# A change to a kernel

A Trainium2 kernel in Tile for eight cores. Each change is traced through the code before it is run; then its result is given, and at the end why.

## The inputs

From the reference program:

~~~python
D_MODEL = 2048
BATCH = 1
SEQ = 256
DEPTH = 1
POOL_WINDOWS = (2, 4, 8, 16)
POOL_GROUPS = 4
POOL_GROUP_DIM = D_MODEL // 16
POOL_WIDTH = POOL_GROUPS * POOL_GROUP_DIM
SB_HEAD_DIM = 128
SB_HEADS = D_MODEL // 256
SB_WIDTH = SB_HEADS * SB_HEAD_DIM
SB_BLOCK = 128
GLA_HEADS = 4
GLA_DK = D_MODEL // 16
GLA_DV = D_MODEL // 16
GLA_KEY_WIDTH = GLA_HEADS * GLA_DK
GLA_WIDTH = GLA_HEADS * GLA_DV
GLA_RANK = 16
GLA_TAU = 16.0
GLA_CHUNK = 64
N_BRANCH = 3
D_FF = ((8 * D_MODEL // 3 + 255) // 256) * 256
RMS_EPS = 1e-6
IN_WIDTHS = (POOL_WIDTH, SB_WIDTH, SB_WIDTH, SB_WIDTH,
             GLA_KEY_WIDTH, GLA_KEY_WIDTH, GLA_WIDTH, GLA_WIDTH, GLA_RANK,
             N_BRANCH * D_MODEL)
IN_COLS = POOL_WIDTH + 3 * SB_WIDTH + 2 * GLA_KEY_WIDTH + 2 * GLA_WIDTH + GLA_RANK + N_BRANCH * D_MODEL
kernel_name = "hybrid_pool_stickbreak_gla_gated"
_first_inputs = setup_float32
_narrow_inputs = setup_float32
~~~

The reference program's inputs, by name, type and shape, before any split over the cores:

~~~text
x: bfloat16 [1, 256, 2048]
c: bfloat16 [1, 2048]
w_ada: bfloat16 [1, 2048, 12288]
b_ada: bfloat16 [1, 12288]
g_norm1: bfloat16 [1, 2048]
w_in: bfloat16 [1, 2048, 11792]
w_pool: bfloat16 [1, 4, 128, 128]
pool_scale: bfloat16 [1, 4, 128]
sb_q_gain: bfloat16 [1, 128]
sb_k_gain: bfloat16 [1, 128]
gla_w_a2: bfloat16 [1, 16, 512]
gla_b_a2: bfloat16 [1, 512]
gla_out_gain: bfloat16 [1, 128]
w_br_pool: bfloat16 [1, 512, 2048]
w_br_sb: bfloat16 [1, 1024, 2048]
w_br_gla: bfloat16 [1, 512, 2048]
w_out: bfloat16 [1, 2048, 2048]
g_norm2: bfloat16 [1, 2048]
w_ff_gate: bfloat16 [1, 2048, 5632]
w_ff_up: bfloat16 [1, 2048, 5632]
w_ff_down: bfloat16 [1, 5632, 2048]
~~~

## The kernel

This version passes the check below. Parts that the changes do not touch are left out, as marked.

~~~python
# ... lines 1 to 6 stand in the diff
AF = mybir.ActivationFunctionType
OP = mybir.AluOpType
P = 128
D = 2048
KT = 16
FF = 704
EPS = 1e-6
LEVELS = (64, 32, 16, 8, 4, 2, 1)
RSP = float(P ** -0.5)
def input_shard_spec():
    return {}
def _consts():
# ... lines 19 to 23 left out
    for h in LEVELS:
        first = (i // (2 * h)) * 2 * h
        right = (i - first) >= h
        sums.append(np.where(right, (j >= first + h) & (j <= i), (j > i) & (j < first + h)))
        masks.append((j // (2 * h) == i // (2 * h)) & ((j % (2 * h)) < h) & right)
# ... lines 29 to 37 left out
    par = np.zeros((8, P, 2), np.float32)
    par[1::2, :, 0] = 1
    par[0::2, :, 1] = 0.5 * RSP
    return cst, sb, pool.astype(ml_dtypes.bfloat16), par
def kernel(tc, ins, outs):
    nc = tc.nc
    out = outs[0][0]
    cst_np, sb_np, pool_np, par_np = _consts()
    cst_d = nc.inline_tensor(cst_np, name="cst_tab")
    sb_d = nc.inline_tensor(sb_np, name="sb_tab")
    pool_d = nc.inline_tensor(pool_np, name="pool_tab")
    par_d = nc.inline_tensor(par_np, name="par_tab")
    eye_d = nc.inline_tensor(np.eye(P, dtype=np.uint8), name="eye_tab")
# ... lines 51 to 57 stand in the diff
    last = []
    def after(a, b):
        tc.add_manual_dep(a.ins, b.ins.name,
                          mybir.DependencyInfo(mybir.DependencyClass.Sync, mybir.DependencyReason.DATA), reason="order")
    def wload(dst, src, depth=3, gate=None):
        i_ = nc.sync.dma_start(out=dst, in_=src)
        if gate is not None:
            after(i_, gate)
        elif len(last) >= depth:
            after(i_, last[-depth])
        last.append(i_)
        return i_
    def kload(dst, src, parts=2, gate=None):
        v = src.rearrange("(k p) c -> p k c", p=P)
        n = dst.shape[1] // parts
        for h in range(parts):
            wload(dst[:, h * n:(h + 1) * n, :], v[:, h * n:(h + 1) * n, :], gate=gate if h == 0 else None)
    with tc.sbuf_pool(name="w", bufs=1) as wp, tc.sbuf_pool(name="s", bufs=1) as sp, \
            tc.psum_pool(name="ps", bufs=8) as pp:
        def ps(name, shape=None, dt=F32):
            return pp.tile(shape or [P, 512], dt, name=name, tag="p", bufs=8)
        def w8(name, n=256):
            return wp.tile([P, KT, n], BF, name=name, tag="w8", bufs=6)
        stg = sp.tile([P, P], BF, name="stg")
# ... lines 82 to 87 stand in the diff
        nc.scalar.dma_start(out=wa_own[:], in_=w_in[bass.ds(spid * 256, 256), 5632:5648].rearrange("(c p) a -> p c a", p=P))
        dmy = sp.tile([P, 1], F32, name="dmy")
        dmo = sp.tile([P, 1], F32, name="dmo")
        nc.vector.memset(dmy[:], 0.0)
        def preload(f):
# ... lines 93 to 98 stand in the diff
        nc.gpsimd.dma_start(out=stg[35:36, :], in_=ins["gla_out_gain"][:, :])
        xt = []
        for t in range(2):
            xt_ = sp.tile([P, D], BF, name=f"x{t}", tag=f"e{t}")
            wload(xt_[:], x[t * P:(t + 1) * P, :])
            xt.append(xt_)
        bada = ins["b_ada"][0].rearrange("(j r c i) -> j r c i", j=6, r=8, c=2)
        nc.sync.dma_start(out=stg[16:28, :], in_=bada[:, bass.ds(pid, 1)].rearrange("j r c i -> j (r c) i"))
        nc.sync.dma_start(out=stg[28:30, :], in_=ins["g_norm1"][0, bass.ds(pid * 256, 256)].rearrange("(c i) -> c i", i=P))
        nc.sync.dma_start(out=stg[30:32, :], in_=ins["g_norm2"][0, bass.ds(pid * 256, 256)].rearrange("(c i) -> c i", i=P))
        wada = {}
        def load_ada(j):
            wada[j] = w8(f"wada{j}")
            kload(wada[j][:], w_ada[:, bass.ds(pid * 256 + j * D, 256)])
        load_ada(1)
        load_ada(0)
        mod = sp.tile([P, 12], F32, name="mod")
        m1f = sp.tile([P, 20], F32, name="m1")
        m1 = m1f[:].bitcast(BF)
# ... lines 118 to 124 stand in the diff
        mr = [sp.tile([P, 8, 2, P], BF, name=f"mr{t}") for t in range(2)]
        XW = (130, 129)
        xsf = [sp.tile([P, XW[t]], F32, name=f"xs{t}") for t in range(2)]
        xs = [b[:].bitcast(BF) for b in xsf]
        xrf = [sp.tile([P, 8, XW[t]], F32, name=f"xr{t}") for t in range(2)]
        xr = [b[:].bitcast(BF) for b in xrf]
        os_ = [sp.tile([P, 256], BF, name=f"os{t}") for t in range(2)]
        or_ = [mr[t][:].rearrange("p r c f -> p r (c f)") for t in range(2)]
        fr = [yr[t][:].rearrange("p r f -> p (r f)").rearrange("p (c r f) -> p c r f", c=2, r=8) for t in range(2)]
        wblk = {}
        def load_blk(name, off, width=P):
            if width == 256:
                wblk[name] = w8(name)
                kload(wblk[name][:], w_in[:, bass.ds(off, width)])
            else:
                wblk[name] = wp.tile([P, KT, width], BF, name=f"w_{name}", tag="w4", bufs=6)
                kload(wblk[name][:], w_in[:, bass.ds(off, width)])
        wA = wp.tile([P, KT, 144], BF, name="wA")
        kload(wA[:, :, 0:P], w_in[:, bass.ds(pg * 128 + par * 1024 + 3584, P)])
# ... lines 144 to 146 left out
        parc = sp.tile([P, 2], F32, name="parc")
        wa2 = sp.tile([16, P], BF, name="wa2")
        ba2 = sp.tile([1, P], BF, name="ba2")
        wpool = sp.tile([P, P], BF, name="wpool")
        nc.sync.dma_start(out=wa2[:], in_=ins["gla_w_a2"][0][:, bass.ds(pg * 128, 128)])
        nc.sync.dma_start(out=ba2[:], in_=ins["gla_b_a2"][:, bass.ds(pg * 128, 128)])
# ... lines 153 to 199 stand in the diff
        nc.vector.tensor_copy(out=ident[:], in_=eye8[:])
        ones = sp.tile([P, P], BF, name="ones")
        nc.vector.memset(ones[:], 1.0)
        mhalf = sp.tile([P, 2], F32, name="mhalf")
        nc.vector.memset(mhalf[:], -0.5)
        col = sp.tile([P, 40], F32, name="col")
        th = sp.tile([P, KT], F32, name="th")
        hc = sp.tile([P, KT], F32, name="hc")
        cT = sp.tile([P, KT], BF, name="cT")
        qgs = sp.tile([P, 1], F32, name="qgs")
        BAD, G1, G2, QG, KG, PSC, OG = 16, 28, 30, 32, 33, 34, 35
        def small():
            pst = ps("pst", [P, P], BF)
            nc.tensor.transpose(pst[:], stg[:], identb[:])
            nc.vector.tensor_copy(out=col[:], in_=pst[:, 0:40])
            nc.scalar.activation(th[:], col[:, 0:16], AF.Tanh, scale=0.5)
            nc.vector.tensor_scalar(out=hc[:], in0=col[:, 0:16], scalar1=0.5, scalar2=None, op0=OP.mult)
            nc.vector.scalar_tensor_tensor(out=cT[:], in0=th[:], scalar=1.0, in1=hc[:], op0=OP.add, op1=OP.mult)
            nc.vector.tensor_scalar(out=qgs[:], in0=col[:, QG:QG + 1], scalar1=RSP, scalar2=None, op0=OP.mult)
        def rsqrt_mean(buf):
            nc.gpsimd.tensor_tensor(out=buf, in0=buf, in1=mhalf[:, 0:buf.shape[-1]], op=OP.pow)
        def ada(j):
            for c in range(2):
                pm = ps("pm")
                for k in range(KT):
                    nc.tensor.matmul(pm[:, 0:1], wada[j][:, k, c * P:(c + 1) * P], cT[:, k:k + 1],
# ... lines 226 to 238 stand in the diff
            xnT = sp.tile([P, KT, 256], BF, name="xnT")
            for t in range(2):
                nc.scalar.activation(xns[t][:, 0:1024], xt[t][:, 0:1024], AF.Square, accum_out=ss[:, t, 0:1])
                nc.vector.scalar_tensor_tensor(out=xns[t][:, 1024:D], in0=xt[t][:, 1024:D], scalar=1.0, in1=xt[t][:, 1024:D],
                                               op0=OP.mult, op1=OP.mult, accum_out=ss[:, t, 1:2])
                r_ = rs1[:, t:t + 1]
                nc.gpsimd.tensor_tensor(out=r_, in0=ss[:, t, 0:1], in1=ss[:, t, 1:2], op=OP.add)
                nc.gpsimd.tensor_scalar(out=r_, in0=r_, scalar1=1.0 / D, scalar2=EPS, op0=OP.mult, op1=OP.add)
                rsqrt_mean(r_)
            for t in range(2):
                nc.vector.tensor_scalar(out=xns[t][:], in0=xt[t][:], scalar1=rs1[:, t:t + 1], scalar2=None, op0=OP.mult)
            small()
            for t in range(2):
                for q in range(2):
                    pt = ps("ptx", [P, 8, P], BF)
                    for i in range(8):
                        k = q * 8 + i
                        nc.tensor.transpose(pt[:, i, :], xns[t][:, k * P:(k + 1) * P], identb[:])
                    dst = xnT[:, q * 8:q * 8 + 8, t * P:(t + 1) * P]
                    if q == 0:
                        nc.scalar.copy(out=dst, in_=pt[:])
                    else:
                        nc.vector.tensor_copy(out=dst, in_=pt[:])
            ada(1)
            nc.vector.scalar_tensor_tensor(out=m1f[:, 0:2], in0=mod[:, 2:4], scalar=1.0, in1=col[:, G1:G1 + 2], op0=OP.add, op1=OP.mult)
# ... lines 264 to 266 left out
            after(last[gB], m1w)
            bcast(m1rf[:], m1f[:], repeat="R p f -> S p R f")
            pwm = ps("pwm")
            for _ in range(7):
                nc.tensor.matmul(pwm[:], identb[:], xnT[:, 0:2, :].rearrange("p k t -> p (k t)"), start=True, stop=True)
            nc.vector.tensor_copy(out=wA[:, :, P:144].rearrange("p (r c) a -> p r c a", c=2), in_=m1r[:, :, 8:40].rearrange("p r (c a) -> p r c a", c=2))
            hT = sp.tile([P, KT, 256], BF, name="hT")
            who = "DADDADDADDADDADP"
            for k in range(KT):
                r, c = divmod(k, 2)
                sc, sh = m1rf[:, r, c:c + 1], m1rf[:, r, 2 + c:3 + c]
                if who[k] == "A":
                    nc.scalar.activation(hT[:, k, :], xnT[:, k, :], AF.Identity, scale=sc, bias=sh)
                else:
                    e_ = nc.vector if who[k] == "D" else nc.gpsimd
                    e_.tensor_scalar(out=hT[:, k, :], in0=xnT[:, k, :], scalar1=sc, scalar2=sh, op0=OP.mult, op1=OP.add)
# ... lines 283 to 299 stand in the diff
                    nc.tensor.matmul(pA[t][:, 0:144], hT[:, k, t * P:(t + 1) * P], wA[:, k, :], start=(k == 0), stop=(k == KT - 1))
            lo = sp.tile([P, 2, 16], BF, name="lo")
            for t in range(2):
# ... lines 303 to 324 stand in the diff
                nc.tensor.matmul(o, lowT[:, t * P:(t + 1) * P], wa2[:], start=True, stop=False)
                nc.tensor.matmul(o, ones[0:1, :], ba2[:], start=False, stop=True)
# ... lines 327 to 357 stand in the diff
                for h in range(2):
                    pS = ps("pS")
                    for i in range(4):
                        l = 4 * h + i
                        dst = pS[:, i * P:(i + 1) * P]
                        if l < 7:
                            nc.tensor.matmul(dst, ke[:, t, o + l, :], qe[:, t, o + l, :], start=True, stop=True)
                        else:
# ... lines 366 to 404 stand in the diff
            spz = sp.tile([P, 384], F32, name="spz", tag="m15", bufs=2)
            lb = sp.tile([P, 384], F32, name="lb", tag="m15", bufs=2)
# ... lines 407 to 483 stand in the diff
                    nc.tensor.transpose(pto[:, c, t * P:(t + 1) * P], xo[:, t, c * P:(c + 1) * P], identb[:])
            xx = sp.tile([P, 4, 256], F32, name="xx", tag="e0")
            xoT, x1T = xx[:, 0:2], xx[:, 2:4]
            nc.vector.tensor_copy(out=xoT, in_=pto[:])
            def br(t):
                tok = slice(t * P, (t + 1) * P)
                for c in range(2):
                    pb = ps("pb")
# ... lines 492 to 494 left out
                    for b, lst in srcs:
                        for n, (wk, r, j) in enumerate(lst):
                            nc.tensor.matmul(pb[:, b * P:(b + 1) * P], wbr[:, wk, cs], yr[j][:, r, tok], start=(n == 0), stop=(n == len(lst) - 1))
                    mg = sp.tile([P, 3, P], F32, name="mg", tag="m15", bufs=2)
                    nc.vector.scalar_tensor_tensor(out=mg[:], in0=gt[:, c, :, tok], scalar=1.0, in1=pb[:, 0:384].rearrange("p (b t) -> p b t", b=3),
                                                   op0=OP.add, op1=OP.mult)
                    nc.vector.tensor_tensor(out=mg[:, 0], in0=mg[:, 0], in1=mg[:, 1], op=OP.add)
                    w_ = nc.vector.tensor_tensor(out=ms[t][:, c, :], in0=mg[:, 0], in1=mg[:, 2], op=OP.add)
                if t == 1:
                    after(gates[0], w_)
                bcast(mr[t][:], ms[t][:], repeat="R p c f -> S p R c f")
# ... lines 506 to 513 left out
            def wo(t, c):
                tok = slice(t * P, (t + 1) * P)
                aw_ = AW[t]
                po = ps("po")
                for k in range(KT):
                    r, cc_ = divmod(k, 2)
                    nc.tensor.matmul(po[:, 0:P], wout[:, k, c * P:(c + 1) * P], mr[t][:, r, cc_, :], start=(k == 0), stop=(k == KT - 1))
                nc.vector.scalar_tensor_tensor(out=x1T[:, c, tok], in0=po[:, 0:P], scalar=gah[:, c:c + 1], in1=xoT[:, c, tok], op0=OP.mult, op1=OP.add)
                nc.scalar.activation(sx2[t][:, c], x1T[:, c, tok], AF.Square)
                nc.vector.tensor_scalar(out=xs[t][:, c * aw_:c * aw_ + P], in0=x1T[:, c, tok], scalar1=v2[:, c:c + 1], scalar2=None, op0=OP.mult)
            def wo_send(t):
                aw_ = AW[t]
                pq = ps("pq")
# ... lines 527 to 529 left out
                if t == 1:
                    after(gates[1], w_)
                bcast(xrf[t][:], xsf[t][:], repeat="R p f -> S p R f")
# ... lines 533 to 535 left out
            nc.vector.scalar_tensor_tensor(out=v2[:], in0=mod[:, 8:10], scalar=1.0, in1=col[:, G2:G2 + 2], op0=OP.add, op1=OP.mult)
            ada(2)
            nc.vector.tensor_scalar(out=gah[:], in0=mod[:, 4:6], scalar1=0.5, scalar2=None, op0=OP.mult)
# ... lines 539 to 547 left out
            def col_bcast(dst, src):
                cb = sp.tile([P, P], F32, name="cb", bufs=2)
                nc.vector.tensor_copy(out=cb[:], in_=src.to_broadcast([P, P]))
                pc = ps("pc")
                nc.tensor.matmul(pc[:, 0:P], cb[:], ident[:], start=True, stop=True)
                nc.vector.tensor_copy(out=dst, in_=pc[:, 0:P])
# ... lines 554 to 556 left out
            def rs2(t):
                s8 = sp.tile([P, 1], F32, name="s8", bufs=2)
                nc.vector.reduce_sum(out=s8[:], in_=xrf[t][:, :, AW[t]:AW[t] + 1].rearrange("p r o -> p (r o)"), axis=mybir.AxisListType.X)
                nc.gpsimd.tensor_scalar(out=s8[:], in0=s8[:], scalar1=1.0 / D, scalar2=EPS, op0=OP.mult, op1=OP.add)
                rsqrt_mean(s8[:])
                return s8
            def ffmm(t, lhs):
                p_ = ps("pf")
# ... lines 565 to 587 left out
            def up_post(t, m, p_):
                a0 = 64 if m == 0 else 0
# ... lines 590 to 594 left out
                nc.vector.scalar_tensor_tensor(out=act[t][0:P - a0, m, :], in0=tu[a0:P], scalar=sh, in1=SL[t][a0:P, m, :], op0=OP.add, op1=OP.mult)
            def down(t, c):
                for q in range(2):
                    pd = ps("pd")
                    for i in range(4):
                        s = 4 * q + i
                        for m in range(6):
                            kk = P
                            nc.tensor.matmul(pd[:, i * P:(i + 1) * P], wd[m][0:kk, s * 256 + c * P:s * 256 + c * P + P], act[t][0:kk, m, :],
                                             start=(m == 0), stop=(m == 5))
                    dst = fs[t][:, c, 4 * q:4 * q + 4, :].rearrange("p s t -> p (s t)")
                    if q:
                        w_ = nc.scalar.copy(out=dst, in_=pd[:])
                    else:
                        nc.vector.tensor_copy(out=dst, in_=pd[:])
                bcast(fr[t][:, c], fs[t][:, c], rearrange="R p S c -> S p R c")
                return w_
            def fin(t):
                pf = ps("pfin")
                for c in range(2):
                    if t == 1 and c == 1:
                        pw = ps("pw2")
                        for _ in range(20):
                            nc.tensor.matmul(pw[:, 0:256], identb[:], identb[:].unsqueeze(1).to_broadcast([P, 2, P]), start=True, stop=True)
                    for r in range(8):
                        nc.tensor.matmul(pf[:, c * P:(c + 1) * P], fr[t][:, c, r, :], identb[:], start=(r == 0), stop=(r == 7))
                tmp = sp.tile([P, 256], F32, name="tmp", tag="k1", bufs=2)
                nc.vector.tensor_tensor(out=tmp[:], in0=pf[:, 0:256], in1=ga2b, op=OP.mult)
                nc.vector.tensor_tensor(out=os_[t][:], in0=tmp[:], in1=x1n[:, t, :], op=OP.add)
                for h in range(t + 1):
                    q = slice(h * 64, h * 64 + 64) if t else slice(0, P)
                    bcast(or_[t][q], os_[t][q], repeat="R p f -> S p R f")
            def store(t):
                st = []
                for h in range(t + 1):
                    q = slice(h * 64, h * 64 + 64) if t else slice(0, P)
                    st.append(nc.sync.dma_start(out=out[t * P + q.start:t * P + q.stop, :], in_=or_[t][q].rearrange("p r c -> p (r c)")))
                return st
            def resid():
                for t in range(2):
                    pt = ps("px1")
                    for c in range(2):
                        nc.tensor.transpose(pt[:, c * P:(c + 1) * P], x1T[:, c, t * P:(t + 1) * P], ident[:])
# ... lines 638 to 640 left out
            p_ = [gate_mm(0, j) for j in range(2)]
            col_bcast(rsb[0], rs2(0)[:])
            for j in range(2):
                gate_post(0, j, p_[j])
            s81 = rs2(1)
            p_ = [gate_mm(1, 0)]
            col_bcast(rsb[1], s81[:])
            p_.append(gate_mm(1, 1))
            for j in range(2):
                gate_post(1, j, p_[j])
# ... lines 651 to 666 left out
            down(1, 0)
            fin(0)
            lastw = down(1, 1)
            after(store(0)[0], lastw)
            fin(1)
# ... lines 672 to 682 stand in the diff
~~~

## The check

Each version is built for the chip and then run in the instruction-level simulator with its race detector on. The run must end, and the outputs must be finite and agree with the reference within bounds. A version can fail by a data race, a semaphore race, a deadlock, NaN or inf, wrong values, a read of memory that it has not written, or a refusal by the build. The simulator fills memory that was never written with NaN and refuses most reads of bytes that still belong to an earlier tile. Tile gives a tile its slot at its first write; tiles of one tag take their slots in the order in which the code first writes them, while other ready work may be reordered; a deadlock over slots is found when the kernel is built. The race detector takes semaphore waits and drains, with what follows from them, as order. Queue order serves between TensorE's matmuls and transposes, except in the row-tile case below; on another engine it does not order a compute instruction's write after an earlier compute instruction's read, whatever the distance. It also counts as data races, when nothing orders them, two engines on one PSUM bank and 32-partition quadrant, reads included; two matmuls from different row tiles of one tiling mode into one bank and quadrant; and two Pool instructions in which different Q7 cores both read or both write the same 16 partitions, the cores being counted from each operand's start partition. A wait on an engine's compute instruction covers its earlier compute instructions. Most reads of SBUF or PSUM bytes last written under another tensor's name are refused, padding included.

## Change 1, to the kernel above

~~~diff
--- before.py
+++ after.py
@@ -1,6 +1,7 @@
 import numpy as np
 import ml_dtypes
 from concourse import mybir, bass
+import concourse.replica_groups as rg
 BF = mybir.dt.bfloat16
 F32 = mybir.dt.float32
 U8 = mybir.dt.uint8
@@ -51,7 +52,8 @@
     pid = nc.sync.partition_id()
     par = pid % 2
     pg = pid // 2
-    vpid = nc.vector.partition_id()
+    vpar = nc.vector.partition_id() % 2
+    tpar = nc.tensor.partition_id() % 2
     w_in = ins["w_in"][0]
     w_ada = ins["w_ada"][0]
     x = ins["x"][0]
@@ -82,6 +84,7 @@
         nc.vector.memset(stg[:], 0.0)
         eye8 = sp.tile([P, P], U8, name="eye8")
         spid = nc.scalar.partition_id()
+        spar = spid % 2
         nc.scalar.dma_start(out=eye8[:], in_=eye_d[:, :])
         nc.scalar.dma_start(out=stg[0:16, :], in_=ins["c"][0].rearrange("(k i) -> k i", i=P))
         wa_own = sp.tile([P, 2, 16], BF, name="wa_own")
@@ -93,6 +96,7 @@
             nc.scalar.activation(dmo[:], dmy[:], f)
         preload(AF.Tanh)
         gpid = nc.gpsimd.partition_id()
+        gpar = gpid % 2
         nc.gpsimd.dma_start(out=stg[32:33, :], in_=ins["sb_q_gain"][:, :])
         nc.gpsimd.dma_start(out=stg[33:34, :], in_=ins["sb_k_gain"][:, :])
         nc.gpsimd.dma_start(out=stg[34:35, :], in_=ins["pool_scale"][0, bass.ds(gpid // 2, 1), :])
@@ -118,7 +122,11 @@
         m1rf = sp.tile([P, 8, 20], F32, name="m1r")
         m1r = m1rf[:].bitcast(BF)
         vs = sp.tile([P, 256], BF, name="vs")
-        vr = sp.tile([P, 8, 256], BF, name="vr")
+        vg = sp.tile([P, 256], BF, name="vg")
+        qk = sp.tile([P, 2, 256], F32, name="qk", tag="k1")
+        snd = sp.tile([P, 256], F32, name="snd", tag="k1b")
+        vn = sp.tile([P, 2, 256], BF, name="vn")
+        snv = sp.tile([P, 256], BF, name="snv")
         ys = [sp.tile([P, 256], BF, name=f"ys{i}") for i in range(2)]
         yr = [sp.tile([P, 8, 256], BF, name=f"yr{i}") for i in range(2)]
         ms = [sp.tile([P, 2, P], BF, name=f"ms{t}") for t in range(2)]
@@ -153,47 +161,16 @@
         nc.sync.dma_start(out=parc[:], in_=par_d[bass.ds(pid, 1)].rearrange("g s t -> (g s) t"))
         gB = len(last)
         wload(cst8[:], cst_d[:, :])
+        load_blk("X", pg * 256 + par * 1024 + 512, 256)
+        load_blk("C", pg * 128 + par * (pg * 128 - 2560) + 5120, 256)
         load_blk("B", pg * 128 + (1 - par) * 4096)
-        load_blk("Q", pid * 128 + 512)
         nc.sync.dma_start(out=sb8[:], in_=sb_d[:, :])
         nc.sync.dma_start(out=wpool[:], in_=ins["w_pool"][0][bass.ds(pg, 1)].rearrange("g c d -> (g c) d"))
         nc.sync.dma_start(out=pmat[:], in_=pool_d[bass.ds(pg, 1)].rearrange("g s t -> (g s) t"))
-        load_blk("K", pid * 128 + 1536)
-        load_blk("V", pid * 128 + 2560)
-        load_blk("R", pg * 128 + 5120)
         xo = sp.tile([P, 2, 256], BF, name="xo")
         wload(xo[:], x[:, bass.ds(pid * 256, 256)].rearrange("(t p) c -> p t c", p=P))
-        for j in range(3):
+        for j in range(2):
             load_blk(f"G{j}", pid * 256 + (5648 + j * D), 256)
-        wbr = w8("wbr")
-        csl = bass.ds(pid * 256, 256)
-        kload(wbr[:, 0:8, :], ins["w_br_sb"][0][:, csl], parts=1)
-        kload(wbr[:, 8:12, :], ins["w_br_gla"][0][:, csl], parts=1)
-        kload(wbr[:, 12:16, :], ins["w_br_pool"][0][:, csl], parts=1)
-        wout = w8("wout")
-        kload(wout[:], ins["w_out"][0][:, csl])
-        for j in (4, 2, 3):
-            load_ada(j)
-        gates = []
-        wg = w8("wg")
-        gates.append(len(last))
-        kload(wg[:], ins["w_ff_gate"][0][:, bass.ds(pid * FF, 256)])
-        wl = wp.tile([P, KT, 896], BF, name="wl")
-        gates.append(len(last))
-        kload(wl[:, :, 0:448], ins["w_ff_gate"][0][:, bass.ds(pid * FF + 256, 448)], parts=4)
-        kload(wl[:, :, 448:896], ins["w_ff_up"][0][:, bass.ds(pid * FF, 448)], parts=4)
-        wu = w8("wu")
-        kload(wu[:], ins["w_ff_up"][0][:, bass.ds(pid * FF + 448, 256)])
-        gates = [last[i] for i in gates]
-        wd = []
-        for i in range(6):
-            t_ = wp.tile([P, D], BF, name=f"wd{i}", tag="w4", bufs=6)
-            wd.append(t_)
-            n, o = (64, 0) if i == 0 else (P, i * P - 64)
-            if i == 0:
-                nc.gpsimd.memset(t_[64:P, :], 0.0)
-            wload(t_[0:n, :], ins["w_ff_down"][0][bass.ds(pid * FF + o, n), :])
-        load_ada(5)
         ident = sp.tile([P, P], F32, name="ident")
         identb = sp.tile([P, P], BF, name="identb")
         nc.vector.tensor_copy(out=identb[:], in_=eye8[:])
@@ -226,13 +203,22 @@
                                      start=(k == 0), stop=(k == KT - 1))
                 i = 2 * j + c
                 nc.vector.tensor_tensor(out=mod[:, i:i + 1], in0=pm[:, 0:1], in1=col[:, BAD + i:BAD + i + 1], op=OP.add)
-        shared = [m1rf[:], vr[:]] + [b[:] for b in yr + mr + xrf]
-        with tc.collective(replica_groups=[list(range(8))], shared_outs=shared, sems=15) as cc:
+        shared = [m1rf[:], vg[:], qk[:, 1], vn[:, 1]] + [b[:] for b in yr + mr + xrf]
+        with tc.collective(replica_groups=[list(range(8))], shared_outs=shared, sems=16) as cc:
             sems = list(cc.sems)
             def bcast(dst, src, repeat=None, rearrange=None):
                 s = sems.pop()
                 inc = cc.remote_dma_broadcast_einops(dst, src, remote_sem=s, repeat=repeat, rearrange=rearrange)
                 cc.wait_inc(s, inc, acquire=[dst])
+            blks = [nc.cur_bb.bb]
+            def swap(dst, src):
+                s = sems.pop()
+                for arm in tc.SwitchCoreId([mybir.EngineType.Pool], n=128):
+                    me = arm.pa
+                    m = rg.get_dma_mask_from_physical(me.rid * 8 + me.pnc, me.rid * 8 + (me.pnc ^ 1))
+                    cc.remote_dma(dst, src, remote_sem=s, pid=me.pnc ^ 1, routing_id=me.rid, dma_engine_mask=m)
+                blks.append(nc.cur_bb.bb)
+                cc.wait_inc(s, bin(m).count("1"), acquire=[dst])
             ss = sp.tile([P, 2, 2], F32, name="ss")
             xns = [sp.tile([P, D], BF, name=f"xn{t}", tag=f"e{2 + t}") for t in range(2)]
             rs1 = sp.tile([P, 2], F32, name="rs1")
@@ -283,17 +269,32 @@
             cst = sp.tile([P, 17 * P], BF, name="cst")
             nc.gpsimd.tensor_copy(out=cst[:, 0:9 * P], in_=cst8[:, 0:9 * P])
             preload(AF.Softplus)
-            def projT(name, c=0):
-                p_ = ps("T" + name)
+            def projT(name, c, p_):
                 for k in range(KT):
                     nc.tensor.matmul(p_[:, 0:256], wblk[name][:, k, c * P:(c + 1) * P], hT[:, k, :], start=(k == 0), stop=(k == KT - 1))
-                return p_
-            def projN(name):
-                p_ = ps("N" + name)
+                    yield
+            def proj():
+                for k in range(KT):
+                    for t in range(2):
+                        nc.tensor.matmul(pX1[t][:, 0:256], hT[:, k, t * P:(t + 1) * P], wblk["X"][:, k, :], start=(k == 0), stop=(k == KT - 1))
+                        yield
                 for t in range(2):
                     for k in range(KT):
-                        nc.tensor.matmul(p_[:, t * P:(t + 1) * P], hT[:, k, t * P:(t + 1) * P], wblk[name][:, k, :], start=(k == 0), stop=(k == KT - 1))
-                return p_
+                        nc.tensor.matmul(pC[:, t, :], hT[:, k, t * P:(t + 1) * P], wblk["C"][:, k, :], start=(k == 0), stop=(k == KT - 1))
+                        yield
+                yield from projT("B", 0, pB)
+                for j in range(3):
+                    for c in range(2):
+                        p_ = ps(f"G{j}{c}")
+                        yield from projT(f"G{j}", c, p_)
+                        nc.scalar.activation(gt[:, c, j, :], p_[:, 0:256], AF.Tanh, scale=0.5)
+            queue = proj()
+            def fill(n):
+                for _ in range(n):
+                    if next(queue, 1) == 1:
+                        return
+            def bc(ap, n):
+                return ap.unsqueeze(1).to_broadcast([P, n, P])
             pA = [ps(f"pA{t}") for t in range(2)]
             for k in range(KT):
                 for t in range(2):
@@ -303,22 +304,19 @@
                 nc.vector.tensor_copy(out=lo[:, t, :], in_=pA[t][:, P:144])
             for t in range(2):
                 nc.scalar.copy(out=vs[:, t * P:(t + 1) * P], in_=pA[t][:, 0:P])
-            bcast(vr[:], vs[:], repeat="R p f -> S p R f")
+            pX1 = [ps(f"pX1{t}") for t in range(2)]
+            fill(6)
+            plo = ps("plo", [P, 256], BF)
+            lowT = sp.tile([16, 256], BF, name="lowT")
+            for t in range(2):
+                nc.tensor.transpose(plo[0:16, t * P:(t + 1) * P], lo[:, t, :], identb[:])
+            nc.vector.tensor_copy(out=lowT[:], in_=plo[0:16, :])
+            swap(vg[:], vs[:])
             nc.gpsimd.tensor_copy(out=cst[:, 9 * P:], in_=cst8[:, 9 * P:])
             sbm = sp.tile([P, 384], BF, name="sbm")
             nc.gpsimd.tensor_copy(out=sbm[:], in_=sb8[:])
             sbn = sp.tile([P, 384], F32, name="sbn")
-            nc.gpsimd.tensor_scalar(out=sbn[:], in0=sbm[:], scalar1=-1.0, scalar2=30000.0, op0=OP.add, op1=OP.mult)
-            plo = ps("plo", [P, 256], BF)
-            lowT = sp.tile([16, 256], BF, name="lowT")
-            for t in range(2):
-                nc.tensor.transpose(plo[0:16, t * P:(t + 1) * P], lo[:, t, :], identb[:])
-            nc.vector.tensor_copy(out=lowT[:], in_=plo[0:16, :])
-            pq_ = ps("pqg", [P, 256], BF)
-            for t in range(2):
-                nc.tensor.transpose(pq_[:, t * P:(t + 1) * P], vs[:, t * P:(t + 1) * P], identb[:])
-            qg = sp.tile([P, 256], BF, name="qg")
-            nc.vector.tensor_copy(out=qg[:], in_=pq_[:])
+            fill(5)
             pX = ps("pX")
             for t in range(2):
                 o = pX[:, t * P:(t + 1) * P]
@@ -327,31 +325,108 @@
             gn = sp.tile([P, 256], BF, name="gn")
             nc.scalar.activation(gn[:], pX[:, 0:256], AF.Softplus, scale=-1.0)
             preload(AF.Exp)
-            pB = projT("B")
-            kg = sp.tile([P, 256], BF, name="kg")
-            nc.scalar.copy(out=kg[:], in_=pB[:, 0:256])
+            pq_ = ps("pqg", [P, 256], BF)
+            for t in range(2):
+                nc.tensor.transpose(pq_[:, t * P:(t + 1) * P], vs[:, t * P:(t + 1) * P], identb[:])
+            qg = sp.tile([P, 256], BF, name="qg")
+            nc.vector.tensor_copy(out=qg[:], in_=pq_[:])
+            fill(21)
+            for t in range(2):
+                nc.vector.tensor_copy(out=snd[:, t * P:(t + 1) * P], in_=pX1[t][:, bass.ds((1 - vpar) * P, P)])
+            for t in range(2):
+                nc.scalar.copy(out=qk[:, 0, t * P:(t + 1) * P], in_=pX1[t][:, bass.ds(spar * P, P)])
+            ssq = sp.tile([P, 4], F32, name="ssq")
+            rqk = sp.tile([P, 4], F32, name="rqk")
+            sqj = sp.tile([P, P], BF, name="sqj")
+            def sumsq(b):
+                for t in range(2):
+                    nc.scalar.activation(sqj[:], qk[:, b, t * P:(t + 1) * P], AF.Square, accum_out=ssq[:, 2 * b + t:2 * b + t + 1])
+                r_ = ssq[:, 2 * b:2 * b + 2]
+                nc.gpsimd.tensor_scalar(out=r_, in0=r_, scalar1=1.0 / P, scalar2=EPS, op0=OP.mult, op1=OP.add)
+                rsqrt_mean(r_)
+            swap(qk[:, 1], snd[:])
+            sumsq(0)
+            nc.gpsimd.tensor_scalar(out=sbn[:], in0=sbm[:], scalar1=-1.0, scalar2=30000.0, op0=OP.add, op1=OP.mult)
             E = sp.tile([P, 2, 8, P], BF, name="E", tag="e0")
+            qe = sp.tile([P, 2, 8, P], BF, name="qe", tag="e1")
+            ke = sp.tile([P, 2, 8, P], BF, name="ke", tag="e2")
+            gt_ = sp.tile([P, D], BF, name="gt", tag="e3")
+            gt = gt_[:, 0:1536].rearrange("p (c j t) -> p c j t", c=2, j=3)
+            q0, q1 = qg[:, 0:P], qg[:, P:256]
+            pC = ps("pC", [P, 2, 256])
             for t in range(2):
                 for h in range(2):
                     pE = ps("pE")
                     nc.tensor.matmul(pE[:], gn[:, t * P:(t + 1) * P], cst[:, t * P + h * 512:t * P + h * 512 + 512], start=True, stop=True)
                     nc.scalar.activation(E[:, t, 4 * h:4 * h + 4, :].rearrange("p l i -> p (l i)"), pE[:], AF.Exp, scale=-1.0 / 16.0)
-            qe = sp.tile([P, 2, 8, P], BF, name="qe", tag="e1")
-            ke = sp.tile([P, 2, 8, P], BF, name="ke", tag="e2")
-            def bc(ap, n):
-                return ap.unsqueeze(1).to_broadcast([P, n, P])
-            q0, q1 = qg[:, 0:P], qg[:, P:256]
+                if t == 0:
+                    nc.vector.tensor_tensor(out=qe[:, 0, 1:8], in0=bc(q0, 7), in1=E[:, 0, 1:8], op=OP.mult)
+                fill(4)
+            nc.vector.tensor_tensor(out=qe[:, 1], in0=bc(q1, 8), in1=E[:, 1], op=OP.mult)
+            sumsq(1)
+            fill(24)
+            nc.scalar.copy(out=snv[:].rearrange("p (t f) -> p t f", t=2), in_=pC[:, :, 0:P])
+            nc.vector.tensor_copy(out=vn[:, 0].rearrange("p (t f) -> p t f", t=2), in_=pC[:, :, P:256])
+            swap(vn[:, 1], snv[:])
+            for j in (2,):
+                load_blk(f"G{j}", pid * 256 + (5648 + j * D), 256)
+            wbr = w8("wbr")
+            csl = bass.ds(pid * 256, 256)
+            kload(wbr[:, 0:8, :], ins["w_br_sb"][0][:, csl], parts=1)
+            kload(wbr[:, 8:12, :], ins["w_br_gla"][0][:, csl], parts=1)
+            kload(wbr[:, 12:16, :], ins["w_br_pool"][0][:, csl], parts=1)
+            wout = w8("wout")
+            kload(wout[:], ins["w_out"][0][:, csl])
+            for j in (4, 2, 3):
+                load_ada(j)
+            gates = []
+            wg = w8("wg")
+            gates.append(len(last))
+            kload(wg[:], ins["w_ff_gate"][0][:, bass.ds(pid * FF, 256)])
+            wl = wp.tile([P, KT, 896], BF, name="wl")
+            gates.append(len(last))
+            kload(wl[:, :, 0:448], ins["w_ff_gate"][0][:, bass.ds(pid * FF + 256, 448)], parts=4)
+            kload(wl[:, :, 448:896], ins["w_ff_up"][0][:, bass.ds(pid * FF, 448)], parts=4)
+            wu = w8("wu")
+            kload(wu[:], ins["w_ff_up"][0][:, bass.ds(pid * FF + 448, 256)])
+            gates = [last[i] for i in gates]
+            wd = []
+            for i in range(6):
+                t_ = wp.tile([P, D], BF, name=f"wd{i}", tag="w4", bufs=6)
+                wd.append(t_)
+                n, o = (64, 0) if i == 0 else (P, i * P - 64)
+                if i == 0:
+                    nc.gpsimd.memset(t_[64:P, :], 0.0)
+                wload(t_[0:n, :], ins["w_ff_down"][0][bass.ds(pid * FF + o, n), :])
+            load_ada(5)
+            for b in range(2):
+                src_ = ssq[:, bass.ds(2 * gpar, 2)] if b == 0 else ssq[:, bass.ds(2 - 2 * gpar, 2)]
+                nc.gpsimd.tensor_copy(out=rqk[:, 2 * b:2 * b + 2], in_=src_)
+            dg = sp.tile([P, 2, P], F32, name="dg", tag="k3")
+            for t in range(2):
+                nc.vector.tensor_scalar(out=dg[:, t, :], in0=ident[:], scalar1=rqk[:, t:t + 1], scalar2=None, op0=OP.mult)
+            thr = sp.tile([P, 256], F32, name="thr", tag="k2", bufs=2)
+            nc.scalar.activation(thr[:].rearrange("p (t f) -> p t f", t=2), pC[:, :, 0:P], AF.Tanh, scale=0.5)
+            preload(AF.Softplus)
+            sr = sp.tile([P, 256], F32, name="sr")
+            nc.vector.scalar_tensor_tensor(out=sr[:].rearrange("p (t f) -> p t f", t=2), in0=thr[:].rearrange("p (t f) -> p t f", t=2), scalar=1.0,
+                                           in1=pC[:, :, 0:P], op0=OP.add, op1=OP.mult)
+            pB = ps("pB")
+            fill(8)
+            pqT = ps("pqT")
+            for t in range(2):
+                nc.tensor.matmul(pqT[:, t * P:(t + 1) * P], qk[:, bass.ds(tpar, 1), t * P:(t + 1) * P].rearrange("p o f -> p (o f)"), dg[:, t, :], start=True, stop=True)
+            qn = sp.tile([P, 256], F32, name="qn", tag="k2", bufs=2)
+            kn = sp.tile([P, 256], F32, name="kn", tag="k2", bufs=2)
+            nc.vector.tensor_scalar(out=qn[:], in0=pqT[:, 0:256], scalar1=qgs[:], scalar2=None, op0=OP.mult)
+            pkT = ps("pkT")
+            for t in range(2):
+                nc.tensor.matmul(pkT[:, t * P:(t + 1) * P], qk[:, bass.ds(1 - tpar, 1), t * P:(t + 1) * P].rearrange("p o f -> p (o f)"), ident[:], start=True, stop=True)
+            nc.vector.tensor_scalar(out=kn[:], in0=pkT[:, 0:256], scalar1=col[:, KG:KG + 1], scalar2=None, op0=OP.mult)
+            fill(8)
+            kg = sp.tile([P, 256], BF, name="kg")
+            nc.scalar.copy(out=kg[:], in_=pB[:, 0:256])
             k0, k1 = kg[:, 0:P], kg[:, P:256]
-            ssq = sp.tile([P, 4], F32, name="ssq")
-            sqj = sp.tile([P, P], BF, name="sqj")
-            sqk = [sp.tile([P, 256], F32, name=f"f{b}", tag="k1", bufs=2) for b in range(2)]
-            def qk_norm(p_, b):
-                for t in range(2):
-                    nc.scalar.activation(sqj[:], p_[:, t * P:(t + 1) * P], AF.Square, accum_out=ssq[:, 2 * b + t:2 * b + t + 1])
-                nc.vector.tensor_copy(out=sqk[b][:], in_=p_[:, 0:256])
-                r_ = ssq[:, 2 * b:2 * b + 2]
-                nc.gpsimd.tensor_scalar(out=r_, in0=r_, scalar1=1.0 / P, scalar2=EPS, op0=OP.mult, op1=OP.add)
-                rsqrt_mean(r_)
             sm = sp.tile([P, 2, 8, P], BF, name="sm", tag="e0")
             def scores(t):
                 o = 1 if t == 0 else 0
@@ -366,39 +441,6 @@
                             nc.tensor.matmul(dst, kg[:, t * P:(t + 1) * P], qg[:, t * P:(t + 1) * P], start=True, stop=True)
                     nc.vector.tensor_tensor(out=sm[:, t, 4 * h:4 * h + 4, :].rearrange("p l i -> p (l i)"), in0=pS[:],
                                             in1=cst[:, (9 + 4 * h) * P:(13 + 4 * h) * P], op=OP.mult)
-            nc.vector.tensor_tensor(out=ke[:, 0], in0=bc(k0, 8), in1=E[:, 0], op=OP.mult)
-            nc.vector.tensor_tensor(out=qe[:, 0, 1:8], in0=bc(q0, 7), in1=E[:, 0, 1:8], op=OP.mult)
-            pQ = projN("Q")
-            qk_norm(pQ, 0)
-            preload(AF.Softplus)
-            pK = projN("K")
-            nc.vector.tensor_tensor(out=qe[:, 1], in0=bc(q1, 8), in1=E[:, 1], op=OP.mult)
-            nc.vector.tensor_tensor(out=ke[:, 1, 0:7], in0=bc(k1, 7), in1=E[:, 1, 0:7], op=OP.mult)
-            dg = sp.tile([P, 2, P], F32, name="dg", tag="k3")
-            for t in range(2):
-                nc.vector.tensor_scalar(out=dg[:, t, :], in0=ident[:], scalar1=ssq[:, t:t + 1], scalar2=None, op0=OP.mult)
-            scores(0)
-            pqT = ps("pqT")
-            for t in range(2):
-                nc.tensor.matmul(pqT[:, t * P:(t + 1) * P], sqk[0][:, t * P:(t + 1) * P], dg[:, t, :], start=True, stop=True)
-            qn = sp.tile([P, 256], F32, name="qn", tag="k2", bufs=2)
-            kn = sp.tile([P, 256], F32, name="kn", tag="k2", bufs=2)
-            nc.vector.tensor_scalar(out=qn[:], in0=pqT[:, 0:256], scalar1=qgs[:], scalar2=None, op0=OP.mult)
-            scores(1)
-            qk_norm(pK, 1)
-            pkT = ps("pkT")
-            for t in range(2):
-                nc.tensor.transpose(pkT[:, t * P:(t + 1) * P], sqk[1][:, t * P:(t + 1) * P], ident[:])
-            nc.vector.tensor_scalar(out=kn[:], in0=pkT[:, 0:256], scalar1=col[:, KG:KG + 1], scalar2=None, op0=OP.mult)
-            pS = ps("pSx")
-            nc.tensor.matmul(pS[:, 0:P], ke[:, 0, 0, :], qe[:, 1, 7, :], start=True, stop=True)
-            ptu = ps("ptu", [P, 256], BF)
-            for t in range(2):
-                nc.tensor.transpose(ptu[:, t * P:(t + 1) * P], kg[:, t * P:(t + 1) * P], identb[:])
-            sx = sp.tile([P, P], BF, name="sx")
-            nc.vector.tensor_copy(out=sx[:], in_=pS[:, 0:P])
-            vg = sp.tile([P, 1, 256], BF, name="vg")
-            nc.vector.tensor_copy(out=vg[:], in_=vr[:, bass.ds(vpid // 2 * 2 + 1, 1), :])
             pZ = ps("pZ")
             nc.tensor.matmul(pZ[:, 0:256], kn[:, 0:P], qn[:], start=True, stop=True)
             nc.tensor.matmul(pZ[:, 256:384], kn[:, P:256], qn[:, P:256], start=True, stop=True)
@@ -407,77 +449,79 @@
             lkm = sp.tile([P, 384], BF, name="lkm")
             blocks = ((0, 0, 256), (1, 256, 384))
             for b, a0, a1 in blocks:
-                nc.scalar.activation(spz[:, a0:a1], pZ[:, a0:a1], AF.Softplus, scale=ssq[:, 2 + b:3 + b])
+                nc.scalar.activation(spz[:, a0:a1], pZ[:, a0:a1], AF.Softplus, scale=rqk[:, 2 + b:3 + b])
             preload(AF.Exp)
+            nc.vector.tensor_tensor(out=ke[:, 0], in0=bc(k0, 8), in1=E[:, 0], op=OP.mult)
+            ptu = ps("ptu", [P, 256], BF)
+            for t in range(2):
+                nc.tensor.transpose(ptu[:, t * P:(t + 1) * P], kg[:, t * P:(t + 1) * P], identb[:])
             un = sp.tile([P, 256], BF, name="un")
             nc.scalar.copy(out=un[:], in_=ptu[:])
-            pO = ps("pO")
-            for t in range(2):
-                dst = pO[:, t * P:(t + 1) * P]
-                v_ = vg[:, 0, t * P:(t + 1) * P]
-                for l in range(8):
-                    nc.tensor.matmul(dst, sm[:, t, l, :], v_, start=(l == 0), stop=(l == 7 and t == 0))
-                if t == 1:
-                    nc.tensor.matmul(dst, sx[:], vg[:, 0, 0:P], start=False, stop=True)
-            sso = sp.tile([P, 2], F32, name="sso")
-            for t in range(2):
-                nc.scalar.activation(sqj[:], pO[:, t * P:(t + 1) * P], AF.Square, scale=RSP, accum_out=sso[:, t:t + 1])
-            nc.gpsimd.tensor_scalar(out=sso[:], in0=sso[:], scalar1=1.0 / P, scalar2=EPS, op0=OP.mult, op1=OP.add)
-            rsqrt_mean(sso[:])
-            pV = projN("V")
-            gt_ = sp.tile([P, D], BF, name="gt", tag="e2")
-            gt = gt_[:, 0:1536].rearrange("p (c j t) -> p c j t", c=2, j=3)
-            def gatep(j, c):
-                pG = projT(f"G{j}", c)
-                nc.scalar.activation(gt[:, c, j, :], pG[:, 0:256], AF.Tanh, scale=0.5)
+            nc.vector.tensor_tensor(out=ke[:, 1, 0:7], in0=bc(k1, 7), in1=E[:, 1, 0:7], op=OP.mult)
             nc.vector.tensor_tensor(out=lkm[:], in0=spz[:], in1=sbm[:], op=OP.mult)
             for b, a0, a1 in blocks:
-                nc.vector.scalar_tensor_tensor(out=lb[:, a0:a1], in0=pZ[:, a0:a1], scalar=ssq[:, 2 + b:3 + b], in1=spz[:, a0:a1],
+                nc.vector.scalar_tensor_tensor(out=lb[:, a0:a1], in0=pZ[:, a0:a1], scalar=rqk[:, 2 + b:3 + b], in1=spz[:, a0:a1],
                                                op0=OP.mult, op1=OP.subtract)
             nc.vector.tensor_tensor(out=lb[:], in0=lb[:], in1=sbn[:], op=OP.add)
+            fill(13)
             pA2 = ps("pA2")
             nc.tensor.matmul(pA2[:, 0:384], cst[:, 0:P], lkm[:], start=True, stop=False)
             nc.tensor.matmul(pA2[:, P:256], ones[:], lkm[:, 256:384], start=False, stop=True)
             nc.vector.tensor_tensor(out=lb[:], in0=lb[:], in1=pA2[:, 0:384], op=OP.subtract)
             aw = sp.tile([P, 384], BF, name="aw")
             nc.scalar.activation(aw[:], lb[:], AF.Exp)
-            vn = sp.tile([P, 256], BF, name="vn")
-            nc.vector.tensor_copy(out=vn[:], in_=pV[:, 0:256])
+            scores(0)
             pP = ps("pP")
             nc.tensor.matmul(pP[:, 0:256], un[:, 0:P], pmat[:, 0:256], start=True, stop=False)
             nc.tensor.matmul(pP[:, P:256], un[:, P:256], pmat[:, 256:384], start=False, stop=True)
             plT = sp.tile([P, 256], BF, name="plT")
             nc.scalar.copy(out=plT[:], in_=pP[:, 0:256])
+            sc2 = sp.tile([P, 2], F32, name="sc2")
+            nc.gpsimd.tensor_tensor(out=sc2[:, 0:1], in0=col[:, PSC:PSC + 1], in1=parc[:, 0:1], op=OP.mult)
+            nc.gpsimd.tensor_tensor(out=sc2[:, 1:2], in0=col[:, OG:OG + 1], in1=parc[:, 1:2], op=OP.mult)
+            scores(1)
+            pS = ps("pSx")
+            nc.tensor.matmul(pS[:, 0:P], ke[:, 0, 0, :], qe[:, 1, 7, :], start=True, stop=True)
+            sx = sp.tile([P, P], BF, name="sx")
+            nc.scalar.copy(out=sx[:], in_=pS[:, 0:P])
+            fill(9)
+            pY = ps("pY")
+            def vnt(t):
+                return vn[:, bass.ds(1 - tpar, 1), t * P:(t + 1) * P].rearrange("p o f -> p (o f)")
+            nc.tensor.matmul(pY[:, 0:P], vnt(0), aw[:, 0:P], start=True, stop=True)
+            nc.tensor.matmul(pY[:, P:256], vnt(0), aw[:, P:256], start=True, stop=False)
+            nc.tensor.matmul(pY[:, P:256], vnt(1), aw[:, 256:384], start=False, stop=True)
+            nc.scalar.copy(out=ys[0][:], in_=pY[:, 0:256])
+            bcast(yr[0][:], ys[0][:], repeat="R p f -> S p R f")
             pP2 = ps("pP2")
-            sc2 = sp.tile([P, 2], F32, name="sc2")
-            nc.vector.tensor_tensor(out=sc2[:, 0:1], in0=col[:, PSC:PSC + 1], in1=parc[:, 0:1], op=OP.mult)
-            nc.vector.tensor_tensor(out=sc2[:, 1:2], in0=col[:, OG:OG + 1], in1=parc[:, 1:2], op=OP.mult)
-            pY = ps("pY")
-            nc.tensor.matmul(pY[:, 0:P], vn[:, 0:P], aw[:, 0:P], start=True, stop=True)
-            nc.tensor.matmul(pY[:, P:256], vn[:, 0:P], aw[:, P:256], start=True, stop=False)
-            nc.tensor.matmul(pY[:, P:256], vn[:, P:256], aw[:, 256:384], start=False, stop=True)
-            nc.vector.tensor_copy(out=ys[0][:], in_=pY[:, 0:256])
-            bcast(yr[0][:], ys[0][:], repeat="R p f -> S p R f")
             nc.tensor.matmul(pP2[:, 0:256], wpool[:], plT[:], start=True, stop=True)
             yp = sp.tile([P, 256], F32, name="yp", tag="k3")
             nc.vector.tensor_scalar(out=yp[:], in0=pP2[:, 0:256], scalar1=sc2[:, 0:1], scalar2=None, op0=OP.mult)
-            gatep(0, 0)
-            pR = projN("R")
-            thr = sp.tile([P, 256], F32, name="thr", tag="k2", bufs=2)
-            nc.scalar.activation(thr[:], pR[:, 0:256], AF.Tanh, scale=0.5)
-            sr = sp.tile([P, 256], F32, name="sr", tag="k2", bufs=2)
-            nc.vector.scalar_tensor_tensor(out=sr[:], in0=thr[:], scalar=1.0, in1=pR[:, 0:256], op0=OP.add, op1=OP.mult)
+            fill(14)
+            pO = ps("pO")
+            for t in range(2):
+                dst = pO[:, t * P:(t + 1) * P]
+                v_ = vg[:, t * P:(t + 1) * P]
+                for l in range(8):
+                    nc.tensor.matmul(dst, sm[:, t, l, :], v_, start=(l == 0), stop=(l == 7 and t == 0))
+                if t == 1:
+                    nc.tensor.matmul(dst, sx[:], vg[:, 0:P], start=False, stop=True)
+            sso = sp.tile([P, 2], F32, name="sso")
+            for t in range(2):
+                nc.scalar.activation(sqj[:], pO[:, t * P:(t + 1) * P], AF.Square, scale=RSP, accum_out=sso[:, t:t + 1])
+            nc.gpsimd.tensor_scalar(out=sso[:], in0=sso[:], scalar1=1.0 / P, scalar2=EPS, op0=OP.mult, op1=OP.add)
+            rsqrt_mean(sso[:])
             yn = sp.tile([P, 256], BF, name="yn")
             for t in range(2):
                 ts_ = slice(t * P, (t + 1) * P)
                 nc.vector.scalar_tensor_tensor(out=yn[:, ts_], in0=pO[:, ts_], scalar=sso[:, t:t + 1], in1=sr[:, ts_], op0=OP.mult, op1=OP.mult)
+            fill(20)
             pyT = ps("pyT", [P, 256], BF)
             for t in range(2):
                 nc.tensor.transpose(pyT[:, t * P:(t + 1) * P], yn[:, t * P:(t + 1) * P], identb[:])
             nc.vector.scalar_tensor_tensor(out=ys[1][:], in0=pyT[:], scalar=sc2[:, 1:2], in1=yp[:], op0=OP.mult, op1=OP.add)
             bcast(yr[1][:], ys[1][:], repeat="R p f -> S p R f")
-            for j, c in ((0, 1), (1, 0), (1, 1), (2, 0), (2, 1)):
-                gatep(j, c)
+            fill(1000)
             pto = ps("pto", [P, 2, 256], BF)
             for c in range(2):
                 for t in range(2):
@@ -672,11 +716,12 @@
             store(1)
         kinds = {"InstMatmult", "InstActivation", "InstTensorTensor", "InstTensorScalarPtr", "InstTensorCopy", "InstTensorReduce",
                  "InstRemoteDMABroadcastHostgenTriggerAnt"}
-        prev = {}
-        for i_ in list(nc.cur_bb.bb.instructions):
-            if type(i_).__name__ not in kinds:
-                continue
-            e_ = i_.engine
-            if e_ in prev:
-                tc.add_manual_dep(i_, prev[e_], mybir.DependencyInfo(mybir.DependencyClass.NoSync, mybir.DependencyReason.DATA), reason="order")
-            prev[e_] = i_.name
+        for bb in blks:
+            prev = {}
+            for i_ in list(bb.instructions):
+                if type(i_).__name__ not in kinds:
+                    continue
+                e_ = i_.engine
+                if e_ in prev:
+                    tc.add_manual_dep(i_, prev[e_], mybir.DependencyInfo(mybir.DependencyClass.NoSync, mybir.DependencyReason.DATA), reason="order")
+                prev[e_] = i_.name
~~~

### Trace

1. Hunks in order.
- Import of `rg`. Registers `vpar`, `tpar`, `spar`, `gpar` replace `vpid`.
- `vr` [P,8,256] goes. `vg`, `qk` (tag k1), `snd` (k1b), `vn` [P,2,256] and `snv` arrive.
- Blocks Q, K, V, R become X and C (tag w8, width 256). Loads from `G2` on move below the third swap.
- `shared` now lists `vg`, `qk[:, 1]`, `vn[:, 1]`. `sems=15` becomes `sems=16`. A helper `swap` appears.
- The projections become a generator `proj` advanced by `fill(n)`. New PSUM tiles: `pX1` twice and `pC`; `pB` moves.
- The middle section is reordered: `sumsq`, `rqk`, `vnt`, and `gt_` moves to e3.
- The ordering pass walks each block in `blks`.

2. Do the generator's closures exist when reached? X yields 16·2 = 32 matmuls, and the fills before `pC` are 6+5+21 = 32, so C's first matmul comes in the first `fill(4)`, after `pC = ps("pC", ...)`. Then 4+4+24 = 32 ends C exactly, before `nc.scalar.copy(out=snv...)`. `pB` is created before `fill(8)`, and 8+8 = 16 ends B before `kg` is copied. The G groups need 96: 13+9+14+20 = 56, and `fill(1000)` drains the rest and issues the last Tanh. `wblk["G2"]` is loaded before the queue reaches it. This closes.

3. Do accumulation groups disturb each other? `pX1[0]` and `pX1[1]` are separate tiles, so separate banks; their interleaved `start` flags do not meet. In `pC`, t=0 runs all sixteen k before t=1 starts in the same bank. The Trainium skill's PSUM page says `first_mm` clears the bits of the bank, not its data, so the finished half keeps its values. Later G groups interleave with other tiles only, each in its own bank. Sound.

4. Slots of tag w8, six: `wada1`, `wada0`, X, C, G0, G1 fill them before any switch. Next come G2 (on `wada1`), `wbr` (`wada0`), `wout` (X), `wada4` (C), `wada2` (G0), `wada3` (G1), `wg` (G2), `wu` (`wbr`), `wada5` (`wada4`). X and C have been read by the time the moved loads are written, and G0 and G1 are read by fills that need none of the later loads. `wg` waits for `w_` of `br(1)`, which needs `wbr` and the gates, both ahead of it. Tag w4 holds B and wd0..wd4, and wd5 takes B's slot. No cycle shows.

5. Are the exchanged columns right? X starts at pg·256 + par·1024 + 512: Q of heads 2pg, 2pg+1 on even cores, K on odd. Each sends half 1−par and keeps half par. Even core: `qk[:,0]` is q, `qk[:,1]` the peer's K of head 2pg. Odd core: `qk[:,0]` is k, `qk[:,1]` q. The q index `tpar` is 0 on even and 1 on odd, which agrees; `rqk` uses `2*gpar` the same way. C on odd cores is pg·256+2560, V of both heads; the first half is sent, the second kept; `vnt` reads index 1−tpar, so even cores read the received half and odd cores the kept one. On even cores C is pg·128+5120, whose first half is R for `sr`. Odd cores put V into `sr`, but `par[0::2, :, 1]` alone is nonzero, so that term is multiplied by zero. `vg` on even cores receives the odd core's GLA v (column 4608 + pg·128). Values agree.

6. Is E read after `sm` takes tag e0? Both `ke` products and both `qe` products are written before `scores(0)` first writes `sm`, so E's readers are ahead of it. `gt_` takes e3 after `xns[1]` was transposed. `pkT` uses a matmul against `ident` in place of a transpose, the same product in fp32. Closed.

7. Tag k1: `qk` names no `bufs` (pool default 1), and `tmp` asks `bufs=2` under the same tag, with `tmp` smaller. Whether the builder accepts differing `bufs` on one tag is not shown in the printed lines. Left open.

8. Semaphore supply. `sems = list(cc.sems)`; `bcast` and now `swap` each run `s = sems.pop()`, and no printed line returns one. Before the change:
- `m1rf`: 1
- `vr`: 1
- `yr[0]`, `yr[1]`: 2
- `mr` in `br(0)`, `br(1)`: 2
- `xrf` in `wo_send(0)`, `wo_send(1)`: 2
- `down(t, c)`, since `fin` reads `fr[t][:, c]` for both t and c: 4
- `fin(0)`: 1, and `fin(1)`: 2

The sum is 15, matching `sems=15` exactly.

9. After the change: the `vr` broadcast is removed, leaving 14, and three swaps are added: `swap(vg[:], vs[:])`, `swap(qk[:, 1], snd[:])`, `swap(vn[:, 1], snv[:])`. Does `swap` pop per arm? No, `s = sems.pop()` stands before the `for arm` loop, so one each. Total 17 against `sems=16`.

10. By hand: `m1rf` leaves 15, the three swaps 12, `yr` 10, `mr` 8, `xrf` 6, four `down` calls 2, `fin(0)` 1, `fin(1)` h=0 0. At h=1, `bcast(or_[1][64:128], ...)` pops an empty list. Could the calls to `down(0, c)` be fewer? They lie in left-out lines, but both c of `fr[0]` are read, and the old constant of 15 requires all four. That the supply equals the argument rests on that exact match; nothing printed shows a spare. The failure falls while the kernel is being traced, before any simulation.

11. Remaining places, briefly. `swap` waits with `bin(m).count("1")` from the last arm; the mask's size on each arm is not shown. `snd` is read by the remote DMA and not rewritten. `sumsq(1)` stands after the second swap's `acquire=[dst]`. `ssq[:, bass.ds(...)]` is an SBUF read on Pool, legal there; PSUM reads with register offsets are on Vector and Scalar.

12. Weighing: data flow, tags and indices close, apart from the `bufs` question in step 7. The semaphore count does not close: seventeen pops from sixteen, certain on every schedule and met while building. The forecast is a refusal at build, with doubt left only for a supply larger than the argument.

Verdict before the run: the build refuses it (chance of passing: 22 in 100).

### Result

The version was refused by the build.

~~~text
AssertionError: a register-held lhsT / LDWEIGHTS address is not supported with float32 operands
~~~

## Trying a fix

The message refuses a float32 `lhsT` whose address is held in a register. The change wrote two such operands: `qk` is F32, and the matmuls into `pqT` and `pkT` take `qk[:, bass.ds(tpar, 1), ...]` and `qk[:, bass.ds(1 - tpar, 1), ...]` as `lhsT`. `vnt` also uses `tpar`, but `vn` is BF. The repair must give TensorE F32 tiles at fixed addresses. Vector can select with `vpar`, as it did from `vr`. Scaling q there by `rqk` makes `dg` needless; `qs` and `ks` take its tag `k3` in turn, so no space is added. Swapping operands would lose the transposition. Steps 8 to 10 found a later fault: one `m1rf`, three swaps, two `yr`, two `mr`, two `xrf`, likely four `down` and three `fin` sends pop 17 semaphores from `sems=16`; 17 supplies them.

~~~diff
--- before.py
+++ after.py
@@ -205,5 +205,5 @@
                 nc.vector.tensor_tensor(out=mod[:, i:i + 1], in0=pm[:, 0:1], in1=col[:, BAD + i:BAD + i + 1], op=OP.add)
         shared = [m1rf[:], vg[:], qk[:, 1], vn[:, 1]] + [b[:] for b in yr + mr + xrf]
-        with tc.collective(replica_groups=[list(range(8))], shared_outs=shared, sems=16) as cc:
+        with tc.collective(replica_groups=[list(range(8))], shared_outs=shared, sems=17) as cc:
             sems = list(cc.sems)
             def bcast(dst, src, repeat=None, rearrange=None):
@@ -403,7 +403,7 @@
                 src_ = ssq[:, bass.ds(2 * gpar, 2)] if b == 0 else ssq[:, bass.ds(2 - 2 * gpar, 2)]
                 nc.gpsimd.tensor_copy(out=rqk[:, 2 * b:2 * b + 2], in_=src_)
-            dg = sp.tile([P, 2, P], F32, name="dg", tag="k3")
-            for t in range(2):
-                nc.vector.tensor_scalar(out=dg[:, t, :], in0=ident[:], scalar1=rqk[:, t:t + 1], scalar2=None, op0=OP.mult)
+            qs = sp.tile([P, 1, 256], F32, name="qs", tag="k3")
+            for t in range(2):
+                nc.vector.tensor_scalar(out=qs[:, :, t * P:(t + 1) * P], in0=qk[:, bass.ds(vpar, 1), t * P:(t + 1) * P], scalar1=rqk[:, t:t + 1], scalar2=None, op0=OP.mult)
             thr = sp.tile([P, 256], F32, name="thr", tag="k2", bufs=2)
             nc.scalar.activation(thr[:].rearrange("p (t f) -> p t f", t=2), pC[:, :, 0:P], AF.Tanh, scale=0.5)
@@ -416,5 +416,7 @@
             pqT = ps("pqT")
             for t in range(2):
-                nc.tensor.matmul(pqT[:, t * P:(t + 1) * P], qk[:, bass.ds(tpar, 1), t * P:(t + 1) * P].rearrange("p o f -> p (o f)"), dg[:, t, :], start=True, stop=True)
+                nc.tensor.matmul(pqT[:, t * P:(t + 1) * P], qs[:, 0, t * P:(t + 1) * P], ident[:], start=True, stop=True)
+            ks = sp.tile([P, 1, 256], F32, name="ks", tag="k3")
+            nc.vector.tensor_copy(out=ks[:], in_=qk[:, bass.ds(1 - vpar, 1), :])
             qn = sp.tile([P, 256], F32, name="qn", tag="k2", bufs=2)
             kn = sp.tile([P, 256], F32, name="kn", tag="k2", bufs=2)
@@ -422,5 +424,5 @@
             pkT = ps("pkT")
             for t in range(2):
-                nc.tensor.matmul(pkT[:, t * P:(t + 1) * P], qk[:, bass.ds(1 - tpar, 1), t * P:(t + 1) * P].rearrange("p o f -> p (o f)"), ident[:], start=True, stop=True)
+                nc.tensor.matmul(pkT[:, t * P:(t + 1) * P], ks[:, 0, t * P:(t + 1) * P], ident[:], start=True, stop=True)
             nc.vector.tensor_scalar(out=kn[:], in0=pkT[:, 0:256], scalar1=col[:, KG:KG + 1], scalar2=None, op0=OP.mult)
             fill(8)
~~~

Both F32 `lhsT` operands now have fixed addresses, and Vector selects the same halves. `ks` waits for the `pqT` matmuls and `yp` for the `pkT` matmuls, which all stand earlier in the code, so tag `k3` makes no cycle. Seventeen semaphores cover the counted pops if the collective accepts that number. The differing `bufs` of tag `k1` and the total space were never reached by the first build, the swap waits were never simulated, and each may hide another fault. Chance of passing: 56 in 100.

The patched version was refused by the build.

~~~text
AssertionError: In a pool, same tags must have the same bufs, align_bytes and offset, but bufs 2 != 1 or align_bytes 32 != 32 or offset None != None for k1
~~~

### A second try, on top of the first

The first fault is gone: the build no longer names the float32 `lhsT`, and the message is the question that step 7 left open. A pool tag takes one `bufs`. The change creates `qk` under `k1` with the default 1, while `tmp` asks for 2 under `k1`; these are the numbers in `bufs 2 != 1`. The alignments and offsets agree. Left-out tiles may likely use `k1` with 2 as well, so here the newcomer leaves, and `qk` becomes a tag of its own. That keeps two slots of 1024 bytes in `k1` beside 2048 bytes for `qk`. To pay for part of this, `sr`, 1024 bytes under its own name, takes a `k1` slot: `yn` reads it before `tmp` is written. The removed `vr` freed 4096 bytes; `qk`, `snd`, `snv` and the wider `vn` use 4096.

~~~diff
--- before.py
+++ after.py
@@ -124,5 +124,5 @@
         vs = sp.tile([P, 256], BF, name="vs")
         vg = sp.tile([P, 256], BF, name="vg")
-        qk = sp.tile([P, 2, 256], F32, name="qk", tag="k1")
+        qk = sp.tile([P, 2, 256], F32, name="qk")
         snd = sp.tile([P, 256], F32, name="snd", tag="k1b")
         vn = sp.tile([P, 2, 256], BF, name="vn")
@@ -409,5 +409,5 @@
             nc.scalar.activation(thr[:].rearrange("p (t f) -> p t f", t=2), pC[:, :, 0:P], AF.Tanh, scale=0.5)
             preload(AF.Softplus)
-            sr = sp.tile([P, 256], F32, name="sr")
+            sr = sp.tile([P, 256], F32, name="sr", tag="k1", bufs=2)
             nc.vector.scalar_tensor_tensor(out=sr[:].rearrange("p (t f) -> p t f", t=2), in0=thr[:].rearrange("p (t f) -> p t f", t=2), scalar=1.0,
                                            in1=pC[:, :, 0:P], op0=OP.add, op1=OP.mult)
~~~

Every printed `k1` tile now asks for two slots, so the tag check closes. The space total returns to that of the passing version except for the small `rqk`. `sr` is written and read before `tmp`, so no slot cycle follows. The swaps are the main doubt: their waited counts, their ordering against the sends, and registers used after the switch blocks have not yet been tried by a simulated run. Chance of passing: 60 in 100.

The patched version passed the check.

The run confirms that the patched version builds and passes; it was not run on a chip. The patch cures both refusals for the check. `sems=17` was not tested alone. The change keeps its swaps, but `ks` now waits for the `pqT` matmuls to free its `k3` slot. Moving `qk` instead of dropping `bufs=2` from `tmp` rested on left-out tiles, and no run compared the two.

## Why change 1 failed

The deciding rule comes from the build's message: a matmul's float32 `lhsT` needs an address known when the kernel is built, and `tpar` is `nc.tensor.partition_id() % 2`, known only at run time. Before the change the same two products read the float32 `sqk[b]`, sliced with constants.

The second refusal has its own rule, also from a message: all tiles of one tag in a pool have the same `bufs`, `align_bytes` and offset, and here only `bufs` differed. Before the change `sqk` and `tmp` both asked for 2.

On a chip. The build refuses this version, so no program exists and nothing reaches a chip.

The trace in hindsight. The forecast was right. The cause was wrong, though: the refusal is the float32 lhsT, which the trace never tested. Steps 9, 10 and 12 decided it on semaphore supply. Step 12 is false in "Data flow, tags and indices close, apart from": the `pqT` and `pkT` lhsT operands do not. Of `tpar`, step 5 checked only which slot it picks; step 6 named the `pkT` matmul and closed it on its product alone; and step 11 weighed register offsets on Pool, Vector and Scalar alone.

The supply count recounts: 15 before, less one, plus three swaps, is 17 against `sems=16`, if the left-out `down(0, c)` calls are as step 10 took them. The patched version has `sems=17`, so no run shows that fault by itself. In the failing build it was not reached, since the lhsT matmuls stand ahead of `fin(1)`; step 12's "met while building" is therefore false too, and so is its "doubt left only for a supply larger than the argument". The `bufs` doubt of step 7 was a real fault: the first try's run refused `k1` for it.

To carry over. Where a change gives a matmul's lhsT an address held in a register, such as one made from the core id, check the operand's dtype: the build refuses a float32 one, while the patched version passes with the bfloat16 one of `vnt`. Where it puts a new tile under an existing tag, compare `bufs`, alignment and offset with the tag's other tiles.
